# A change to a kernel

A Trainium2 kernel in Tile. Each change is traced through the code before it is run; then its result is given, and at the end why.

## The inputs

From the reference program:

~~~python
D_MODEL = 1024
BATCH = 1
SEQ = 1024
DEPTH = 1
DEC_BATCH = 8
DEC_SEQ = 4
PAST_LEN = 8192
PAGE_SIZE = 128
D_CONV = D_MODEL // 2
CONV_W = 31
HEAD_SIZE = 64
D_RWKV = D_MODEL
N_HEADS_RWKV = D_RWKV // HEAD_SIZE
LORA_DECAY = 64
LORA_AAA = 64
LORA_GATE = 160
D_FF = 3 * D_MODEL
FFN_CONV_W = 3
N_BRANCH = 2
D_RW_IN = 3 * D_RWKV + LORA_DECAY + LORA_AAA + LORA_GATE
D_IN = 2 * D_CONV + D_RW_IN + N_BRANCH * D_MODEL
RMS_EPS = 1e-6
LN_EPS = 1e-5
GN_EPS = 64e-5
kernel_name = "hybrid_conformer_rwkv7_convffn_step"
_first_inputs = setup_inputs
_narrow_inputs = setup_inputs
~~~

The reference program's inputs, by name, type and shape:

~~~text
x_prompt: float32 [1, 1024, 1024]
x_sample: float32 [8, 4, 1024]
state_conv: float32 [1, 8, 30, 512]
state_shift: float32 [1, 8, 3360]
state_wkv: float32 [1, 8, 16, 64, 64]
state_ffn: float32 [1, 8, 2, 6144]
norm_mix_g: float32 [1, 1024]
w_in: float32 [1, 1024, 6432]
conv_dw_w: float32 [1, 31, 512]
conv_dw_b: float32 [1, 512]
conv_ln_g: float32 [1, 512]
conv_ln_b: float32 [1, 512]
w_conv_out: float32 [1, 512, 1024]
rw_mu: float32 [1, 3360]
rw_w0: float32 [1, 1024]
rw_w2: float32 [1, 64, 1024]
rw_a0: float32 [1, 1024]
rw_a2: float32 [1, 64, 1024]
rw_g2: float32 [1, 160, 1024]
rw_k_k: float32 [1, 1024]
rw_k_a: float32 [1, 1024]
rw_r_k: float32 [1, 16, 64]
rw_ln_g: float32 [1, 1024]
rw_ln_b: float32 [1, 1024]
w_rw_out: float32 [1, 1024, 1024]
w_mix_out: float32 [1, 1024, 1024]
norm_ffn_g: float32 [1, 1024]
w_up: float32 [1, 1024, 6144]
ffn_dw_w: float32 [1, 3, 6144]
ffn_dw_b: float32 [1, 6144]
w_down: float32 [1, 3072, 1024]
norm_final_g: float32 [1024]
~~~

## The kernel

This version passes the check below. Parts that the changes do not touch are left out, as marked.

~~~python
import math
from contextlib import ExitStack
import concourse.bass as bass
import concourse.tile as tile
from concourse import mybir
F32 = mybir.dt.float32
F32R = mybir.dt.float32r
I32 = mybir.dt.int32
AF = mybir.ActivationFunctionType
ALU = mybir.AluOpType
AX = mybir.AxisListType
PSUM = bass.MemoryType.PSUM
DRAM = bass.MemoryType.DRAM
T = 1056
TP = 1024
NB = 3
BW = 352
D = 1024
# ... lines 19 to 22 left out
NSH = 27
DF = 3072
CW = 31
DEC = math.exp(-0.5)
class Net:
    def __init__(self, tc, a, o):
        self.tc, self.nc, self.a, self.o = tc, tc.nc, a, o
        self.clock = 0.0
    def pool(self, es, name, bufs=1, **kw):
        return es.enter_context(self.tc.tile_pool(name=name, bufs=bufs, **kw))
# ... lines 33 to 42 stand in the diff
        return hi, lo
    def mm(self, out, l, r, start, stop):
        self.nc.tensor.matmul(out, l, r, start=start, stop=stop)
        n = 1
# ... lines 47 to 61 left out
    def project_g(self, w, x, nk, evac, m=128):
        (wh, wl), (xh, xl) = w, x
        for b in range(NB):
            ps = self.pm.tile([128, 512], F32, tag="mm", name="mm")
            s = slice(b * BW, (b + 1) * BW)
            for k in range(nk):
                self.mm3(ps[:m, :BW], (wh[:, k, :m], wl[:, k, :m]), (xh[:, k, s], xl[:, k, s]),
                         k == 0, k == nk - 1)
                if k < nk - 1:
                    yield 0
            evac(b, s, ps[:m, :BW])
            yield 0
    def project(self, *a, **k):
        self.run(self.project_g(*a, **k))
    def split_tok(self, b, ps, prompt, sample):
        t0 = b * BW
        n = min(TP - t0, BW)
        prompt(t0, n, ps[:, :n])
        if n < BW:
            sample(ps[:, n:BW].rearrange("p (b t) -> p b t", t=4))
    def build(self):
        with ExitStack() as es:
            self.cp = self.pool(es, "const")
            self.dr = self.pool(es, "scratch", space=DRAM)
            self.hp = self.pool(es, "h")
# ... lines 87 to 94 stand in the diff
                    xs, w0 = self.load_in(e)
                    self.norm_in(e, xs)
# ... lines 97 to 102 stand in the diff
    def consts(self, e):
        nc, a = self.nc, self.a
        cp = self.cp
        self.ident = cp.tile([128, 128], F32, name="ident")
# ... lines 107 to 118 left out
        for nm, v in (("rms", 1e-6), ("ln", 1e-5), ("gn", 64e-5)):
# ... lines 120 to 123 left out
        groups = [
            [("norm_mix_g", rows(one("norm_mix_g"))), ("mu", rows(one("rw_mu")[0:3328])),
             ("mu_l", one("rw_mu")[3328:3360].rearrange("(j p) -> j p", j=1)),
             ("w0", rows(one("rw_w0"))), ("a0", rows(one("rw_a0"))), ("k_k", rows(one("rw_k_k"))),
             ("k_a", rows(one("rw_k_a"))), ("r_k", rows(a["rw_r_k"].rearrange("l h n -> (l h n)"))),
# ... lines 129 to 139 left out
        for gi, g in enumerate(groups):
# ... lines 141 to 149 left out
    def turn(self, gi):
        nc = self.nc
        st, n, g = self.groups[gi]
        ps = self.pw_tile()
        nc.tensor.transpose(ps[:, :n], st[:n, :], self.ident[:n, :n])
        dst = self.cp.tile([128, n], F32, name=f"par{gi}")
# ... lines 156 to 160 left out
        if gi == 0:
            mu, k_a = dst[:, 8:8 + NSH], self.par["k_a"]
# ... lines 163 to 165 left out
            self.oka = self.cp.tile([128, 8], F32, name="oka")
            nc.vector.tensor_scalar(out=self.oka, in0=k_a, scalar1=-1.0, scalar2=1.0, op0=ALU.mult, op1=ALU.add)
            self.nkk = self.cp.tile([128, 8], F32, name="nkk")
            nc.vector.tensor_scalar(out=self.nkk, in0=self.par["k_k"], scalar1=-1.0, scalar2=None, op0=ALU.mult)
    def col(self, nm, j):
        return self.par[nm][:, j:j + 1]
    TOK = [(i * 128, 128) for i in range(8)] + [(1024, 32)]
# ... lines 173 to 189 left out
    def norm_in(self, e, xts):
# ... lines 191 to 194 left out
        for g in range(3):
            xs = []
            ss = sums[:, 3 * g:3 * g + 3]
            for q in range(3):
                t0, n = self.TOK[3 * g + q]
# ... lines 200 to 202 left out
            for q in range(3):
                t0, n = self.TOK[3 * g + q]
# ... lines 205 to 209 left out
            c0 = xs[0][1]
# ... lines 211 to 220 left out
    def mixer_a(self, w0):
        nc, a = self.nc, self.a
        w_in = a["w_in"][0]
# ... lines 224 to 227 left out
        self.done = set()
# ... lines 229 to 234 left out
        self.d_rkv = two("d_k"), two("d_r"), two("d_v")
# ... lines 236 to 271 left out
    def T4(self, nm):
        return self.t4.tile([128, 1056], F32, tag="t4", name=nm)
    def conv_start(self, e):
# ... lines 275 to 277 left out
        hs = []
# ... lines 279 to 283 left out
    def conv_proj(self, cv, i, w=None):
        nc, a = self.nc, self.a
        cp, hs, us = cv
        w_in, h = a["w_in"][0], (self.hH, self.hL)
        sg, u = (cp.tile([128, 1056], F32, tag=x, name=x) for x in ("sg", "cu"))
        v = cp.tile([128, 8, 34], F32, tag="us", name="us")
        ps = self.pw_tile()
# ... lines 291 to 297 left out
        def ev(b, s, ps):
            def prompt(t0, n, p):
                nc.vector.tensor_tensor(out=u[:, 30 + t0:30 + t0 + n], in0=p, in1=sg[:, t0:t0 + n], op=ALU.mult)
            def sample(p):
                nc.vector.tensor_tensor(out=v[:, :, 30:34], in0=p, in1=sg[:, TP:T].rearrange("p (b t) -> p b t", t=4), op=ALU.mult)
            self.split_tok(b, ps, prompt, sample)
        yield from self.project_g(w, h, 8, ev)
        us[i] = (sg, u, v)
    def conv_taps(self, cv, i):
        nc = self.nc
        cp, hs, us = cv
# ... lines 309 to 317 left out
        pr = self.T4("cpr")[:, 0:8 * 4 * CW].rearrange("p (b t w) -> p b t w", b=8, w=CW)
# ... lines 319 to 324 left out
        ps = self.pw_tile()
# ... lines 326 to 338 left out
    def ln_block(self, b):
        nc = self.nc
        W = self.LNW
# ... lines 342 to 350 left out
        ps = self.pw_tile()
# ... lines 352 to 356 left out
        ps = self.pw_tile()
# ... lines 358 to 360 left out
        for i in range(4):
            nc.scalar.activation(out=C[:, i], in_=C[:, i], func=AF.Identity, scale=self.col("cln_g", i), bias=self.col("cln_b", i))
        nc.scalar.activation(out=Q, in_=C, func=AF.Tanh, scale=0.5)
        nc.vector.scalar_tensor_tensor(out=C, in0=Q, scalar=1.0, in1=C, op0=ALU.add, op1=ALU.mult)
        nc.sync.dma_start(out=self.d_cs[:, :, s], in_=C)
    def conv_in(self):
        nc = self.nc
        self.e_sg.close()
        self.cvp = self.pool(self.e_sg, "conv", side="right")
        self.cs = [self.cvp.tile([128, 4, T], F32R, name=f"cs{x}") for x in "HL"]
        for b in range(NB):
            s = slice(b * BW, (b + 1) * BW)
            c = self.cvp.tile([128, 4, BW], F32, tag="cs", name="cs", bufs=2)
            nc.sync.dma_start(out=c, in_=self.d_cs[:, :, s])
            h, l = (t[:, :, s] for t in self.cs)
            nc.scalar.activation(out=h, in_=c, func=AF.Copy, scale=0.5)
            nc.vector.scalar_tensor_tensor(out=l, in0=c, scalar=0.5, in1=h.bitcast(F32), op0=ALU.mult, op1=ALU.subtract)
    def conv_out(self, i):
        nc, a = self.nc, self.a
        job = lambda i: self.wjob(a["w_conv_out"][0][:, i * 128:(i + 1) * 128], 4)
        w = job(0) if i == 0 else self.cw
        ga = self.cvp.tile([128, T], F32, tag="ga", name="ga", bufs=2)
# ... lines 383 to 385 left out
        yield from self.project_g(w, self.cs, 4, lambda b, s, ps: nc.vector.scalar_tensor_tensor(
            out=ga[:, s], in0=ga[:, s], scalar=1.0, in1=ps, op0=ALU.add, op1=ALU.mult))
        nc.sync.dma_start(out=self.d_ma[i], in_=ga)
    def gate(self, i, x):
        nc = self.nc
        c0 = ZG + x * D + i * 128
        w = self.wjob(self.a["w_in"][0][:, c0:c0 + 128])
        dst = (self.d_ga, self.d_gb)[x][i]
        g = self.T4("gt")
        yield from self.project_g(w, (self.hH, self.hL), 8,
                                  lambda b, s, ps: nc.scalar.activation(out=g[:, s], in_=ps, func=AF.Tanh, scale=0.5))
        nc.sync.dma_start(out=dst, in_=g[:, :T])
    def rkv_tile(self, j, n):
        nc = self.nc
        jj = (8, 0, 16)[n] + j
        t = self.T4("krv"[n])
        c0 = ZR + jj * 128
        yield from self.shifted(self.wjob(self.a["w_in"][0][:, c0:c0 + 128]), jj, t)
        nc.sync.dma_start(out=self.d_rkv[n][j // 2][:, j % 2], in_=t)
        self.done.add(("rkv", j, n))
    def shift_state(self):
        nc, a = self.nc, self.a
        with ExitStack() as e2:
            shp = self.pool(e2, "shp")
            ss = shp.tile([8, 3360], F32, name="ss8")
# ... lines 411 to 418 left out
    def shifted(self, w, j, out, m=128):
        nc = self.nc
        om, mu = self.omu[:m, j:j + 1], self.par["mu"][:m, j:j + 1]
        bc = self.bcol[:m, j]
        add = lambda o, i: nc.vector.scalar_tensor_tensor(out=o, in0=i, scalar=mu, in1=o, op0=ALU.mult, op1=ALU.add)
        def ev(b, s, ps):
            t0 = b * BW
            nc.scalar.activation(out=out[:m, s], in_=ps, func=AF.Copy, scale=om)
            n = min(TP - t0, BW)
            add(out[:m, t0 + 1:t0 + n], ps[:, 0:n - 1])
            if b:
                add(out[:m, t0:t0 + 1], bc[:, b - 1:b])
            if n == BW:
                nc.vector.tensor_copy(out=bc[:, b:b + 1], in_=ps[:, n - 1:n])
            else:
                x = out[:m, TP:T].rearrange("p (b t) -> p b t", t=4)
                z = ps[:, n:BW].rearrange("p (b t) -> p b t", t=4)
                add(x[:, :, 1:4], z[:, :, 0:3])
                add(x[:, :, 0], self.shT[:m, j])
                nc.vector.tensor_copy(out=self.shcol[:m, j, 0:1], in_=ps[:, n - 1:n])
                nc.vector.tensor_copy(out=self.shcol[:m, j, 1:9], in_=z[:, :, 3])
        yield from self.project_g(w, (self.hH, self.hL), 8, ev, m)
    def lora_weights(self, es):
        nc, a = self.nc, self.a
        lp = self.pool(es, "lora_w")
        def wl(nm, load):
            raw = self.T4("lw")[:, 0:D]
            load(raw)
            hi = lp.tile([128, D], F32R, name=f"l_{nm}h")
            return raw, hi
        w2, a2, g2 = a["rw_w2"][0], a["rw_a2"][0], a["rw_g2"][0]
        def dup(src):
            def load(raw):
                nc.sync.dma_start(out=raw[0:64], in_=src)
                nc.sync.dma_start(out=raw[64:128], in_=src)
            return load
        WL = AL = lp.tile([128, D], F32R, name="l_wal")
        raw, WH = wl("w", dup(w2))
        nc.scalar.activation(out=WH, in_=raw, func=AF.Copy)
        nc.gpsimd.tensor_tensor(out=WL[0:64], in0=raw[0:64], in1=WH[0:64].bitcast(F32), op=ALU.subtract)
        yield
        raw, AH = wl("a", dup(a2))
        nc.scalar.activation(out=AH, in_=raw, func=AF.Copy)
        nc.gpsimd.tensor_tensor(out=AL[64:128], in0=raw[64:128], in1=AH[64:128].bitcast(F32), op=ALU.subtract)
        yield
        QL = lp.tile([128, D], F32R, name="l_ql")
        raw, QH = wl("g", lambda raw: nc.sync.dma_start(out=raw, in_=g2[0:128]))
        nc.scalar.activation(out=QH, in_=raw, func=AF.Copy)
        nc.gpsimd.tensor_tensor(out=QL, in0=raw, in1=QH.bitcast(F32), op=ALU.subtract)
        yield
        def g3(raw):
            for i in range(3):
                nc.sync.dma_start(out=raw[32 * i:32 * (i + 1)], in_=g2[128:160])
        raw, RH = wl("r", g3)
        RT = self.wp.tile([128, 8, 128], F32R, tag="whi", name="whi").rearrange("p a b -> p (a b)")
        nc.scalar.activation(out=RH[0:64], in_=raw[0:64], func=AF.Copy)
        nc.scalar.activation(out=RT[64:96], in_=raw[64:96], func=AF.Copy)
        nc.gpsimd.tensor_tensor(out=RH[64:96], in0=raw[64:96], in1=RT[64:96].bitcast(F32), op=ALU.subtract)
# ... lines 477 to 479 left out
        nc.vector.memset(rst[:, 0:TP].rearrange("p (c t) -> p c t", t=64)[:, :, 0], 0.0)
        nc.vector.memset(rst[:, TP:T].rearrange("p (c t) -> p c t", t=4)[:, :, 0], 0.0)
        self.lw = (WH, AH, WL, QH, QL, RH, rst)
    def lora_in(self, es):
        nc, a = self.nc, self.a
        w_in = a["w_in"][0]
# ... lines 486 to 509 left out
        self.lo = (XW, XA, GH, GL, G1)
    def lora_out(self, j):
# ... lines 512 to 516 left out
        sg = self.T4("ls")[:, :T]
# ... lines 518 to 540 left out
        for t, dst in ((cum, self.d_cum), (al, self.d_alr), (go, self.d_gout)):
            nc.sync.dma_start(out=dst[j // 2][:, j % 2], in_=t)
    def wkv_consts(self):
# ... lines 544 to 552 left out
        for p in range(4):
# ... lines 554 to 557 left out
            for q in range(2):
# ... lines 559 to 561 left out
                nc.gpsimd.tensor_tensor(
                    out=x.rearrange("p (b t) -> p b t", t=4), in0=x.rearrange("p (b t) -> p b t", t=4),
                    in1=r.rearrange("p (b o) -> p b o", o=1).to_broadcast([32, 8, 4]), op=ALU.mult)
# ... lines 565 to 578 left out
    def rstd(self, sm, src, n, scale, eps):
        nc = self.nc
        return self.rsqrt([sm.tile([128, n], F32, tag=f"r{x}{n}", name=f"r{x}") for x in "vyt"], src, scale, eps)
    def rsqrt(self, tiles, src, scale, eps):
        nc = self.nc
        v, y, t = tiles
        nc.vector.tensor_scalar(out=v, in0=src, scalar1=scale, scalar2=eps, op0=ALU.mult, op1=ALU.add)
        nc.vector.tensor_scalar(out=y.bitcast(I32), in0=v.bitcast(I32), scalar1=1, scalar2=None, op0=ALU.logical_shift_right)
        nc.vector.tensor_scalar(out=y.bitcast(I32), in0=y.bitcast(I32), scalar1=-1.0, scalar2=float(0x5F3759DF),
                                op0=ALU.mult, op1=ALU.add)
        for _ in range(3):
            nc.vector.scalar_tensor_tensor(out=t, in0=y, scalar=-0.5, in1=y, op0=ALU.mult, op1=ALU.mult)
# ... lines 591 to 597 stand in the diff
        self.t2_left = self.T2N
        self.want = 0
        self.t_stage = {}
        self.st, self.pr, self.ch = {}, {}, {}
        with ExitStack() as e:
            self.t4 = self.pool(e, "t4b", 2)
            self.t2 = self.pool(e, "t2", self.T2N)
            self.e_sg = ExitStack()
            self.sg = self.pool(self.e_sg, "stage", 3, side="right")
            self.ln = self.pool(e, "lanes", 1)
            self.sm = self.pool(e, "small", 2)
            sp = self.pool(e, "samples")
            self.sG, self.sQK = (sp.tile([128, 4, 64], F32, name=x) for x in ("sG", "sQK"))
# ... lines 611 to 615 left out
            self.d_bv = [self.dr.tile([128, 2, TP], F32, name=f"d_bv{i}") for i in range(ND // 2)]
            self.drive([self.s_chain(), self.s_comb(), self.s_stage(), self.s_norm(), self.s_prep(), self.s_samples(), self.s_ln(), self.s_y(), self.s_shift()],
                       self.fillers())
            self.e_sg.close()
    NH = 2 * ND
    def drive(self, streams, fill):
        live = [[g, 0.0] for g in streams]
        more = True
        while live:
# ... lines 625 to 635 left out
            wait = next(x[0], None)
            if wait is None:
                live = [y for y in live if y is not x]
            else:
                x[1] = self.clock + wait
# ... lines 641 to 643 left out
    def wait(self, *keys):
        while not all(k in self.done for k in keys):
            yield self.POLL
    def take(self, n, rank=0):
        if rank == 2:
            self.want = n
        while self.t2_left < n + (0 if rank else self.want):
# ... lines 651 to 653 left out
        self.t2_left -= n
    def s_chain(self):
        for n in range(self.NH):
            yield from self.wait(("comb", n))
            yield from self.chain(n)
            self.done.add(("chain", n))
    def s_stage(self):
        for n in range(self.NH):
            yield from self.wait(("prep", n))
            yield self.W_STAGE
            yield from self.stage(n)
            self.done.add(("stage", n))
            self.t_stage[n] = self.clock
    def s_comb(self):
        for n in range(self.NH):
            yield from self.wait(("stage", n))
            yield max(0, self.t_stage[n] + self.TINV - self.clock)
            yield from self.combine(n)
            self.done.add(("comb", n))
    def s_norm(self):
        for n in range(self.NH):
            yield from self.wait(("chain", n))
            yield from self.take(3, 1)
            yield from self.group_norm(n)
            self.done.add(("gn", n))
            self.t2_left += 3
# ... lines 680 to 692 stand in the diff
            yield from self.take(n)
            yield from g
            self.t2_left += n
        for g in range(2):
            for j in range(4 * g, 4 * g + 4):
                yield from self.wait(("prep", j // 2 * 4 + self.SQ[j // 2]))
# ... lines 699 to 702 left out
            self.done.add(("steps", g))
        for j in range(4, 8):
            yield from one(self.samples_state(j), 3)
    def s_ln(self):
        for b in range(self.NLN):
            yield from self.wait(("chain", b))
            yield from self.take(2)
            yield from self.ln_block(b)
            self.t2_left += 2
        self.done.add("ln")
    def s_y(self):
        nc = self.nc
        yield from self.wait("gates", ("rkv", ND - 1, 2))
        for J in range(ND // 2):
            j = slice(2 * J, 2 * J + 2)
            for q in range(5):
                yield from self.wait(("gn", 4 * J + q) if q < 4 else ("steps", J // 2))
            qs = [q for q in range(4) if ("y", 4 * J + q) not in self.done]
            bl = ([slice(256 * qs[0], 256 * qs[-1] + 256)] if qs else []) + [slice(TP, T)]
            if qs and qs[-1] == 3:
                bl = [slice(256 * qs[0], T)]
            for s in bl:
                y = self.hL[:, j, s].bitcast(F32)
                nc.sync.dma_start(out=y, in_=self.d_y[J][:, :, s])
                n = 1 + (s.stop - s.start) // 600
                w = (s.stop - s.start) // n
                for i in range(n):
                    s1 = slice(s.start + i * w, s.start + (i + 1) * w)
                    self.y_split(j, s1, self.hL[:, j, s1].bitcast(F32))
            yield 6000
    def s_shift(self):
        nc = self.nc
        yield from self.wait(*[("rkv", j, x) for j in range(ND) for x in range(3)])
# ... lines 736 to 750 left out
    def fillers(self):
# ... lines 752 to 756 left out
        while gates or tiles or conv:
# ... lines 758 to 762 left out
            elif gates and due():
                yield from self.gate(*gates.pop(0))
                if not gates:
                    self.done.add("gates")
# ... lines 767 to 770 left out
    def T2(self, shape, nm):
# ... lines 772 to 774 left out
        t = self.t2.tile([128, 576], F32, tag="t2", name=nm)
# ... lines 776 to 781 left out
    def pc_tile(self):
        return self.pw.tile([128, 512], F32, tag="c", name="c", bufs=1)
    def prep(self, n):
        nc = self.nc
        J, q = divmod(n, 4)
        smp = q == self.SQ[J]
        W = 288 if smp else 256
        k, cum, alr, r, v = (self.T2([128, 2, W], x) for x in ("k", "cum", "alr", "r", "v"))
        for t, d in ((k, self.d_rkv[0]), (cum, self.d_cum), (alr, self.d_alr), (r, self.d_rkv[1]), (v, self.d_rkv[2])):
            nc.sync.dma_start(out=t[:, :, 0:256], in_=d[J][:, :, 256 * q:256 * q + 256])
            if smp:
                nc.sync.dma_start(out=t[:, :, 256:288], in_=d[J][:, :, TP:T])
        P = self.T2([128, 520], "P")
        PP = P.rearrange("p (u c t) -> p u c t", u=2, t=65)
        PS_ = self.sm.tile([128, 2, 8, 5], F32, tag="PS", name="PS", bufs=1) if smp else None
        ch = lambda t: t[:, :, 0:256].rearrange("p u (c t) -> p u c t", t=64)
        sp = lambda t: t[:, :, 256:288].rearrange("p u (b t) -> p u b t", t=4)
# ... lines 799 to 805 stand in the diff
            nc.scalar.activation(out=PS_[:, :, :, 1:5], in_=sp(cum), func=AF.Exp, scale=-DEC)
            nc.gpsimd.tensor_copy(out=self.sPC[:, 2 * J:2 * J + 2], in_=PS_[:, :, :, 4])
        nc.scalar.activation(out=cum, in_=cum, func=AF.Exp, scale=DEC)
        ip = cum
        kn = self.T2([128, 2, W], "kn")
        for u in range(2):
# ... lines 812 to 821 stand in the diff
            vs = self.sm.tile([128, 2, 32], F32, tag="vs", name="vs")
            bt4 = lambda t: t.rearrange("p u (b t) -> p u b t", t=4)
# ... lines 824 to 837 stand in the diff
                neg(nin[hs[x], o:8:2], ps[hs[o], 128 + x:136:2])
        m = 8
        if smp:
            for u in range(2):
                self.mm(ps[:, 32 * u:32 * u + 32], self.bones, t1[:, u, 256:288], True, True)
            neg(nin[:, 8:72], ps[:, 0:64])
            m = 72
        nc.vector.reciprocal(out=nin[:, :m], in_=nin[:, :m])
# ... lines 846 to 856 stand in the diff
        yield self.W_BV
        bv = t1
        for u in ([slice(0, 1), slice(1, 2)] if smp else [slice(0, 2)]):
# ... lines 860 to 863 left out
        nc.sync.dma_start(out=self.d_bv[J][:, :, 256 * q:256 * q + 256], in_=bv[:, :, 0:256])
        if smp:
            nc.gpsimd.tensor_copy(out=self.sbv[:, 2 * J % 4:2 * J % 4 + 2], in_=bv[:, :, 256:288])
            for x, t in enumerate((t2, km)):
# ... lines 868 to 880 stand in the diff
    TINV = 29750
    def stage(self, n):
        nc = self.nc
        E, BK, PC, nin, v = self.pr[n]
        LQ = self.sg.tile([128, 8, 128], F32, tag="LQ", name="LQ")
        for g in range(2):
            c4 = slice(4 * g, 4 * g + 4)
            for x in range(2):
                p, q = slice(64 * x, 64 * x + 64), slice(64 - 64 * x, 128 - 64 * x)
                ps = self.pw_tile()
                pv = ps.rearrange("p (c t) -> p c t", t=128)
                for c in range(4):
                    self.mm(pv[:, c], BK[p, 4 * g + c], E[x][p, 4 * g + c], True, True)
                nc.vector.tensor_tensor(out=LQ[p, c4, 0:64], in0=pv[p, :, 0:64],
                                        in1=nin[p, c4].rearrange("p (c o) -> p c o", o=1).to_broadcast([64, 4, 64]), op=ALU.mult)
                nc.gpsimd.memset(LQ[64 * x + 32:64 * x + 64, c4, 0:32], 0.0)
                nc.vector.tensor_tensor(out=LQ[p, c4, 64:128], in0=pv[p, :, 64:128],
                                        in1=self.tri[p, 1:2].to_broadcast([64, 4, 64]), op=ALU.mult)
                nc.vector.tensor_tensor(out=E[x][q, c4].rearrange("p c (q t) -> p c q t", q=2), in0=pv[q].rearrange("p c (q t) -> p c q t", q=2),
                                        in1=self.tri[q].rearrange("p (o q) t -> p o q t", o=1).to_broadcast([64, 4, 2, 64]), op=ALU.mult)
# ... lines 901 to 903 left out
        for x in range(2):
            for d in range(2):
                nc.sync.dma_start(out=dL[x, d].rearrange("c i j -> i c j"), in_=LQ[64 * x + 32 * d:64 * x + 32 * d + 32, :, 32 * d:32 * d + 32])
# ... lines 907 to 919 stand in the diff
            for d in range(2):
                p = 64 * x + 32 * d
                nc.sync.dma_start(out=LQ[p:p + 32, :, 32 * d:32 * d + 32],
# ... lines 923 to 929 left out
        yield from self.wait(*([("chain", n - 2)] if n > 1 else []))
        UV = self.sg.tile([128, 8, 2, 64], F32, tag="UV", name="UV", bufs=2)
        ps = self.pw_tile()
# ... lines 933 to 936 left out
        for o in range(2):
            for x in range(2):
                q = slice(64 - 64 * x, 128 - 64 * x)
                nc.scalar.activation(out=uv[q, :, o, x], in_=pv[64 * o:64 * o + 64, :, x], func=AF.Copy)
        self.st[n] = (E, LQ, BK, UV)
        self.t2_left += 1
    def combine(self, n):
        nc = self.nc
        E, LQ, BT, UV = self.st[n]
        D11 = self.sm.tile([128, 8, 32], F32, tag="D11", name="D11", bufs=1)
# ... lines 947 to 949 left out
        ps = self.pw_tile()
        pv = ps[:, 0:256].rearrange("p (c t) -> p c t", t=32)
        for x in range(2):
            p, q = slice(64 * x, 64 * x + 32), slice(64 * x + 32, 64 * x + 64)
            for c in range(8):
                self.mm(pv[q, c], LQ[p, c, 32:64], D11[p, c], True, True)
        for x in range(2):
            q = slice(64 * x + 32, 64 * x + 64)
# ... lines 958 to 968 left out
    def chain(self, n):
        nc = self.nc
        J, q = divmod(n, 4)
        E, LQ, BT, UV = self.st[n]
        PC, nin = self.pr[n][2:4]
        hs = [slice(0, 64), slice(64, 128)]
# ... lines 975 to 989 left out
        else:
            S0 = self.carry
            for x in range(2):
                nc.scalar.activation(out=UV[hs[x], 0:8:4, x], in_=two(S0)[hs[x]], func=AF.Copy)
            SP = scaled(lambda x: two(S0)[hs[x]], 0)
        Y = self.pw.tile([128, 512], F32, tag="y", name="y", bufs=1)
        yv = Y.rearrange("p (m x t) -> p m x t", m=4, x=2)
        yield 800
        for c in range(4):
            yo = lambda u, x: yv[hs[(c + x) % 2], 2 * u + c // 2, x]
            R = self.pc_tile()
            for u, x in ux:
                self.mm(at(R, u, x), E[x][:, 4 * u + c, 0:64], UV[:, 4 * u + c, x], True, True)
            R0 = self.sm.tile([128, 128], F32, tag="R0", name="R0")
            nc.vector.tensor_copy(out=R0, in_=R[:, :128])
            for u, x in ux:
                self.mm(yo(u, x), E[x][:, 4 * u + c, 64:128], UV[:, 4 * u + c, x], c == u == 0, False)
            yield self.LAT[0]
            U = self.pc_tile()
            for u, x in ux:
                self.mm(at(U, u, x), LQ[hs[x], 4 * u + c, 0:64], at(R0, u, x), True, True)
            for x in range(2):
                nc.vector.tensor_tensor(out=UV[hs[x], c:8:4, x], in0=two(U[:, :128])[hs[x]], in1=up(nin, c, x), op=ALU.mult)
            yield self.LAT[1]
            X = self.pc_tile()
            for u, x in ux:
                self.mm(at(X, u, x), BT[:, 4 * u + c, hs[x]], UV[:, 4 * u + c, x], True, True)
            if c < 3:
                dst = lambda u, x: UV[hs[x], 4 * u + c + 1, x]
            else:
                Sf = self.sm.tile([128, 128], F32, tag="Sf", name="Sf")
                dst = lambda u, x: at(Sf, u, x)
            for u, x in ux:
                nc.vector.scalar_tensor_tensor(out=dst(u, x), in0=at(X, u, x), scalar=PC[hs[x], 4 * u + c:4 * u + c + 1],
                                               in1=at(SP, u, x), op0=ALU.mult, op1=ALU.add)
            if c < 3:
                SP = scaled(lambda x: UV[hs[x], c + 1:8:4, x], c + 1)
            for u, x in ux:
                self.mm(yo(u, x), LQ[hs[x], 4 * u + c, 64:128], UV[hs[x], 4 * u + c, x], False, c == 3 and u == 1)
            if c < 3:
                yield self.LAT[2]
        self.carry = Sf
        self.Y = self.sm.tile([128, 512], F32, tag="Yev", name="Yev", bufs=1)
        nc.scalar.activation(out=self.Y, in_=Y, func=AF.Copy)
    LAT = (950, 1050, 1200)
    def group_norm(self, n):
        nc = self.nc
        J, q = divmod(n, 4)
        Y, Sf = self.Y, self.carry
        if q == 3:
# ... lines 1040 to 1045 left out
            nc.sync.dma_start(out=self.o["p_wkv"][0, 0, 4 * J:4 * J + 4].rearrange("h v k -> v h k"),
                              in_=so.rearrange("p (h k) -> p h k", h=4))
        s = slice(256 * q, 256 * q + 256)
        ld = []
        for d, x in ((self.d_bv, "bvl"), (self.d_gout, "gol")):
            ld.append(self.T2([128, 2, 256], x))
            nc.sync.dma_start(out=ld[-1], in_=d[J][:, :, s])
        yc = Y
        y1 = self.T2([128, 2, 256], "y1")
        g8 = lambda t: t.rearrange("p (g t) -> p g t", t=64)
        self.normed(g8(Y), g8(yc), sq=g8(y1.rearrange("p u t -> p (u t)")))
        yield self.W_GN
        ps = self.pw_tile()
        for m in range(4):
            self.tr(ps[:, m * 128:(m + 1) * 128], yc[:, m * 128:(m + 1) * 128], self.ident)
        pv, yv = ps.rearrange("p (u m o t) -> p u m o t", u=2, m=2, o=2), y1.rearrange("p u (m o t) -> p u m o t", m=2, o=2)
        for u in range(2):
            lg, lb = self.col("ln_g", 2 * J + u), self.col("ln_b", 2 * J + u)
            nc.scalar.activation(out=y1[0:64, u], in_=ps[0:64, 256 * u:256 * u + 256], func=AF.Identity, scale=lg[0:64], bias=lb[0:64])
            for o in range(2):
                nc.scalar.activation(out=yv[64:128, u, :, o], in_=pv[64:128, u, :, 1 - o], func=AF.Identity,
                                     scale=lg[64:128], bias=lb[64:128])
        for t, op in zip(ld, (ALU.add, ALU.mult)):
            nc.vector.tensor_tensor(out=y1, in0=y1, in1=t, op=op)
        if self.free():
            self.y_split(slice(2 * J, 2 * J + 2), s, y1)
            self.done.add(("y", n))
        else:
            nc.sync.dma_start(out=self.d_y[J][:, :, s], in_=y1)
    def free(self):
        return "gates" in self.done and ("rkv", ND - 1, 2) in self.done
    def y_split(self, j, s, y):
        nc = self.nc
        nc.scalar.activation(out=self.hH[:, j, s], in_=y, func=AF.Copy)
        nc.vector.tensor_tensor(out=self.hL[:, j, s], in0=y, in1=self.hH[:, j, s].bitcast(F32), op=ALU.subtract)
    def normed(self, y, yc, n=8, sq=None):
        nc = self.nc
        up = lambda t: t.rearrange("p (g o) -> p g o", o=1).to_broadcast([128, n, 64])
        mu = self.sm.tile([128, n], F32, tag=f"mu{n}", name="mu")
        nc.vector.tensor_reduce(out=mu, in_=y, axis=AX.X, op=ALU.add)
# ... lines 1086 to 1089 left out
        vs = self.sm.tile([128, n], F32, tag=f"vsum{n}", name="vsum")
        nc.vector.tensor_reduce(out=vs, in_=sq, axis=AX.X, op=ALU.add)
        rs = self.rstd(self.sm, vs, n, 1.0 / 64, 64e-5)
        nc.vector.tensor_tensor(out=yc, in0=yc, in1=up(rs), op=ALU.mult)
    def samples_in(self, j):
        nc, a = self.nc, self.a
        ARs, BKs, vs, PCs = self.ch[j]
        hs = [slice(0, 64), slice(64, 128)]
# ... lines 1098 to 1105 left out
        ps = self.pw_tile()
# ... lines 1107 to 1117 left out
        ps = self.pw_tile()
# ... lines 1119 to 1123 left out
        ps = self.pw_tile()
        self.tr(ps[:32, 0:128], vs, self.ident)
        self.tr(ps[:64, 128:256], f(BKs), self.ident)
        UV = self.sUV[:, j]
# ... lines 1128 to 1133 left out
        G = self.pw_tile()
# ... lines 1135 to 1161 left out
        ps = self.pw_tile()
# ... lines 1163 to 1190 left out
        ps = self.pw_tile()
# ... lines 1192 to 1223 left out
    def merge(self, mH, mL):
        nc, a = self.nc, self.a
        with ExitStack() as e:
            lp = self.pool(e, "mld", 2)
            for i in range(ND):
                w = self.wjob(a["w_rw_out"][0][:, i * 128:(i + 1) * 128])
                def ev(b, s, ps):
                    ma = lp.tile([128, BW], F32, tag="ma", name="ma")
                    nc.sync.dma_start(out=ma, in_=self.d_ma[i][:, s])
                    gb = lp.tile([128, BW], F32, tag="gb", name="gb")
                    nc.sync.dma_start(out=gb, in_=self.d_gb[i][:, s])
                    nc.vector.scalar_tensor_tensor(out=gb, in0=gb, scalar=1.0, in1=ps, op0=ALU.add, op1=ALU.mult)
                    nc.vector.tensor_tensor(out=gb, in0=gb, in1=ma, op=ALU.add)
                    nc.scalar.activation(out=mH[:, i, s], in_=gb, func=AF.Copy, scale=0.5)
                    nc.vector.scalar_tensor_tensor(out=mL[:, i, s], in0=gb, scalar=0.5, in1=mH[:, i, s].bitcast(F32),
                                                   op0=ALU.mult, op1=ALU.subtract)
# ... lines 1240 to 1255 left out
    def mix(self, xp, mH, mL, uH, uL, rs):
# ... lines 1257 to 1265 left out
        for i in range(ND):
# ... lines 1267 to 1281 left out
            def ev(b, s, ps):
                x = xT[:, s]
                nc.vector.tensor_tensor(out=x, in0=ps, in1=x, op=ALU.add)
                if i == 0:
                    nc.scalar.activation(out=ssum[:, s], in_=x, func=AF.Square)
                else:
                    sq = xp.tile([128, BW], F32, tag="sq", name="sq", bufs=1)
                    nc.scalar.activation(out=sq, in_=x, func=AF.Square)
                    nc.vector.tensor_tensor(out=ssum[:, s], in0=ssum[:, s], in1=sq, op=ALU.add)
                nc.scalar.activation(out=uH[:, i, s], in_=x, func=AF.Copy, scale=gk)
                nc.vector.scalar_tensor_tensor(out=uL[:, i, s], in0=x, scalar=gk, in1=uH[:, i, s].bitcast(F32),
                                               op0=ALU.mult, op1=ALU.subtract)
                if i == ND - 1 and b:
                    norm(b - 1)
# ... lines 1296 to 1307 left out
    G = 3
    def ffn(self, eu, uH, uL, rs):
        nc, a = self.nc, self.a
        G = self.G
# ... lines 1312 to 1331 left out
    def ffn_up(self, g, fp, cp, uH, uL, rs):
# ... lines 1333 to 1337 left out
        for x in range(2):
            c0 = x * DF + g * G * 128
            nc.sync.dma_start(out=st[x], in_=sf[:, c0:c0 + G * 128])
            so.append(cp.tile([18, G * 128], F32, tag="so", name="so"))
        out = []
        for n in range(G):
            i = g * G + n
            cu = []
            for x in range(2):
# ... lines 1347 to 1354 left out
                def ev(b, s, ps):
                    def prompt(t0, m, p):
                        nc.vector.tensor_tensor(out=u[:, 2 + t0:2 + t0 + m], in0=p, in1=rs[:, t0:t0 + m], op=ALU.mult)
                    def sample(p):
                        nc.vector.tensor_tensor(out=us[:, :, 2:6], in0=p, in1=rs[:, TP:T].rearrange("p (b t) -> p b t", t=4), op=ALU.mult)
                    self.split_tok(b, ps, prompt, sample)
                    if b == 0:
                        self.flush()
# ... lines 1363 to 1408 left out
    def wjob2(self, src, nk, lo_eng=None):
# ... lines 1410 to 1412 left out
        raw = v(self.rp.tile([128, 8, 128], F32, tag="wraw", name="wraw"))
        hi = v(self.wp.tile([128, 8, 128], F32R, tag="whi", name="whi"))
        lo = v(self.wp.tile([128, 8, 128], F32R, tag="wlo", name="wlo"))
# ... lines 1416 to 1419 left out
    def ffn_last(self, g, f, acc, room):
# ... lines 1421 to 1423 left out
        for h in range(4):
            raw = self.rp.tile([128, 8, 128], F32, tag="wraw", name="wraw")
            raw = raw.rearrange("p a b -> p (a b)")[:, :G * 256].rearrange("p (k c) -> p k c", c=256)
# ... lines 1427 to 1430 left out
        with ExitStack() as e:
            xp = self.pool(e, "fin", 2)
            last = None
            for t0, t1 in ((0, 3), (3, 6), (6, 9)):
                toks = self.TOK[t0:t1]
                c0 = toks[0][0]
# ... lines 1437 to 1457 left out
    def final(self, xp, acc, toks, ssum):
        nc = self.nc
        c0 = toks[0][0]
        ps = self.pw_tile()
        for q, (t0, n) in enumerate(toks):
# ... lines 1463 to 1471 left out
        for q, (t0, n) in enumerate(toks):
# ... lines 1473 to 1504 left out
    for name, shape in OUTS:
# ... lines 1506 to 1510 left out
~~~

## The check

Each version is built for the chip and then run in the instruction-level simulator with its race detector on. The run must end, and the outputs must be finite and agree with the reference within bounds. A version can fail by a data race, a semaphore race, a deadlock, NaN or inf, wrong values, a read of memory that it has not written, or a refusal by the build. The simulator fills memory that was never written with NaN and refuses most reads of bytes that still belong to an earlier tile. Tile gives a tile its slot at its first write; tiles of one tag take their slots in the order in which the code first writes them, while other ready work may be reordered; a deadlock over slots is found when the kernel is built. The race detector takes semaphore waits and drains, with what follows from them, as order. Queue order serves between TensorE's matmuls and transposes, except in the row-tile case below; on another engine it does not order a compute instruction's write after an earlier compute instruction's read, whatever the distance. It also counts as data races, when nothing orders them, two engines on one PSUM bank and 32-partition quadrant, reads included; two matmuls from different row tiles of one tiling mode into one bank and quadrant; and two Pool instructions in which different Q7 cores both read or both write the same 16 partitions, the cores being counted from each operand's start partition. A wait on an engine's compute instruction covers its earlier compute instructions. Most reads of SBUF or PSUM bytes last written under another tensor's name are refused, padding included.

## Change 1, to the kernel above

~~~diff
--- before.py
+++ after.py
@@ -33,10 +33,10 @@
     def wjob(self, src, nk=8, lo_eng=None):
         nc = self.nc
         m = src.shape[-1]
-        raw = self.rp.tile([128, 8, 128], F32, tag="wraw", name="wraw")
         hi = self.wp.tile([128, 8, 128], F32R, tag="whi", name="whi")
         lo = self.wp.tile([128, 8, 128], F32R, tag="wlo", name="wlo")
-        nc.sync.dma_start(out=raw[:, :nk, :m], in_=src.rearrange("(k p) c -> p k c", p=128))
+        raw = self.rp.tile([128, 8, 128], F32, tag="wraw", name="wraw") if self.rp else lo[:, :, :].bitcast(F32)
+        nc.sync.dma_start(out=(raw if self.rp else lo)[:, :nk, :m], in_=(src if self.rp else src.bitcast(F32R)).rearrange("(k p) c -> p k c", p=128))
         nc.scalar.activation(out=hi[:, :nk, :m], in_=raw[:, :nk, :m], func=AF.Copy)
         (lo_eng or nc.vector).tensor_tensor(
             out=lo[:, :nk, :m], in0=raw[:, :nk, :m], in1=hi[:, :nk, :m].bitcast(F32), op=ALU.subtract)
@@ -87,8 +87,8 @@
             self.hH = self.hp.tile([128, 8, T], F32R, name="hH")
             self.hL = self.hp.tile([128, 8, T], F32R, name="hL")
             self.wp = self.pool(es, "weights", 2)
-            with ExitStack() as e1:
-                self.rp = self.pool(e1, "wraw", 1)
+            with ExitStack() as e1, ExitStack() as er:
+                self.rp = self.pool(er, "wraw", 1)
                 with ExitStack() as e:
                     self.pm = self.pool(e1, "pm", 4, space=PSUM)
                     self.pw = self.pool(e1, "pw", 2, space=PSUM)
@@ -97,6 +97,8 @@
                 with ExitStack() as e:
                     self.t4 = self.pool(e, "t4", 8)
                     self.mixer_a(w0)
+                er.close()
+                self.rp = None
                 self.mixer_b()
             self.rp = self.pool(es, "wraw2", 2)
             self.tail()
@@ -591,7 +593,7 @@
             nc.vector.tensor_tensor(out=t, in0=t, in1=v, op=ALU.mult)
             nc.vector.scalar_tensor_tensor(out=y, in0=t, scalar=1.5, in1=y, op0=ALU.add, op1=ALU.mult)
         return y
-    T2N = 12
+    T2N = 14
     def mixer_b(self):
         nc, a = self.nc, self.a
         self.wkv_consts()
@@ -680,13 +682,13 @@
     def s_prep(self):
         for n in range(self.NH):
             k = [("rkv", j, x) for j in (n // 4 * 2, n // 4 * 2 + 1) for x in range(3)]
-            if n > 2:
-                k.append(("chain", n - 3))
             if n == 8 + self.SQ[2]:
                 k.append(("steps", 0))
             yield from self.wait(*k)
             yield from self.take(8, 2)
             yield from self.prep(n)
+            yield from self.wait(*([("chain", n - 3)] if n > 2 else []))
+            self.operands(n)
             self.done.add(("prep", n))
     def s_samples(self):
         def one(g, n):
@@ -799,7 +801,7 @@
         e8 = lambda t: t.rearrange("p (u c) t -> p u c t", u=2)
         nc.gpsimd.memset(PP[:, :, :, 0:1], 1.0)
         nc.scalar.activation(out=PP[:, :, :, 1:65], in_=ch(cum), func=AF.Exp, scale=-DEC)
-        PC = self.sm.tile([128, 8], F32, tag="PC", name="PC", bufs=3)
+        PC = self.sm.tile([128, 8], F32, tag="PC", name="PC", bufs=4)
         nc.scalar.copy(out=PC.rearrange("p (u c) -> p u c", u=2), in_=PP[:, :, :, 64])
         if smp:
             nc.gpsimd.memset(PS_[:, :, :, 0:1], 1.0)
@@ -812,10 +814,7 @@
             nc.scalar.activation(out=kn[:, u], in_=k[:, u], func=AF.Copy, scale=self.nkk[:, 2 * J + u:2 * J + u + 1])
         t1 = self.T2([128, 2, W], "t1")
         nc.scalar.activation(out=t1, in_=kn, func=AF.Square)
-        E = [self.sg.tile([128, 8, 128], F32, tag=f"E{x}", name=f"E{x}") for x in range(2)]
         hs = [slice(0, 64), slice(64, 128)]
-        for x, p in enumerate(hs):
-            nc.vector.tensor_tensor(out=e8(E[x])[p, :, :, 0:64], in0=ch(kn)[p], in1=PP[p, :, :, 0:64], op=ALU.mult)
         if smp:
             ARs = self.sm.tile([128, 2, 2, 32], F32, tag="ARs", name="ARs")
             BKs = self.sm.tile([128, 2, 2, 32], F32, tag="BKs", name="BKs")
@@ -824,14 +823,19 @@
             nc.gpsimd.tensor_tensor(out=bt4(ARs[:, :, 0]), in0=sp(kn), in1=PS_[:, :, :, 0:4], op=ALU.mult)
             nc.gpsimd.tensor_tensor(out=bt4(ARs[:, :, 1]), in0=sp(r), in1=PS_[:, :, :, 1:5], op=ALU.mult)
             nc.gpsimd.tensor_copy(out=vs, in_=v[:, :, 256:288])
-        t2 = kn
-        nc.vector.tensor_tensor(out=t2, in0=kn, in1=alr, op=ALU.mult)
+        nc.vector.tensor_tensor(out=alr, in0=alr, in1=k, op=ALU.mult)
+        t2, km = alr, k
+        for u in range(2):
+            j = 2 * J + u
+            nc.scalar.activation(out=k[:, u], in_=k[:, u], func=AF.Copy, scale=self.oka[:, j:j + 1])
+            nc.vector.scalar_tensor_tensor(out=k[:, u], in0=alr[:, u], scalar=self.col("k_a", j), in1=k[:, u], op0=ALU.mult, op1=ALU.add)
+            nc.scalar.activation(out=alr[:, u], in_=alr[:, u], func=AF.Copy, scale=self.nkk[:, j:j + 1])
         yield self.W_NIN
         ps = self.pw_tile()
         for u in range(2):
             for m in range(2):
                 self.mm(ps[:, 128 + 4 * u + 2 * m:130 + 4 * u + 2 * m], t1[:, u, 128 * m:128 * m + 128], self.bones[:, 0:128:64], True, True)
-        nin = self.sm.tile([128, 72], F32, tag="nin", name="nin", bufs=3)
+        nin = self.sm.tile([128, 72], F32, tag="nin", name="nin", bufs=4)
         neg = lambda o, i: nc.vector.tensor_scalar(out=o, in0=i, scalar1=-1.0, scalar2=-1e-24, op0=ALU.mult, op1=ALU.min)
         for o in range(2):
             for x in range(2):
@@ -846,11 +850,6 @@
         if smp:
             s2 = t2[:, :, 256:288]
             nc.vector.tensor_tensor(out=s2, in0=s2, in1=nin[:, 8:72].rearrange("p (u t) -> p u t", u=2), op=ALU.mult)
-        for u in range(2):
-            j = 2 * J + u
-            nc.scalar.activation(out=alr[:, u], in_=alr[:, u], func=AF.Identity, scale=self.col("k_a", j), bias=self.oka[:, j:j + 1])
-        nc.vector.tensor_tensor(out=alr, in0=alr, in1=k, op=ALU.mult)
-        km = alr
         for u in range(2):
             nc.vector.scalar_tensor_tensor(out=t1[:, u], in0=r[:, u], scalar=self.col("r_k", 2 * J + u), in1=km[:, u],
                                            op0=ALU.mult, op1=ALU.mult)
@@ -868,13 +867,24 @@
                 nc.gpsimd.tensor_tensor(out=BKs[:, :, x], in0=t[:, :, 256:288], in1=ip[:, :, 256:288], op=ALU.mult)
             for u in range(2):
                 self.ch[2 * J + u] = (ARs[:, u], BKs[:, u], vs[:, u], self.sPC[:, 2 * J + u])
+        self.pr[n] = (P, kn, r, t2, km, ip, PC, nin, v)
+        self.t2_left += 1
+    def operands(self, n):
+        nc = self.nc
+        P, kn, r, t2, km, ip, PC, nin, v = self.pr[n]
+        hs = [slice(0, 64), slice(64, 128)]
+        PP = P.rearrange("p (u c t) -> p u c t", u=2, t=65)
+        ch = lambda t: t[:, :, 0:256].rearrange("p u (c t) -> p u c t", t=64)
+        e8 = lambda t: t.rearrange("p (u c) t -> p u c t", u=2)
+        E = [self.sg.tile([128, 8, 128], F32, tag=f"E{x}", name=f"E{x}") for x in range(2)]
         BK = self.sg.tile([128, 8, 128], F32, tag="BK", name="BK")
         for x, p in enumerate(hs):
+            nc.vector.tensor_tensor(out=e8(E[x])[p, :, :, 0:64], in0=ch(kn)[p], in1=PP[p, :, :, 0:64], op=ALU.mult)
             nc.vector.tensor_tensor(out=e8(E[x])[p, :, :, 64:128], in0=ch(r)[p], in1=PP[p, :, :, 1:65], op=ALU.mult)
             nc.vector.tensor_tensor(out=e8(BK)[p, :, :, 64 * x:64 * x + 64], in0=ch(t2)[p], in1=ch(ip)[p], op=ALU.mult)
             nc.vector.tensor_tensor(out=e8(BK)[p, :, :, 64 - 64 * x:128 - 64 * x], in0=ch(km)[p], in1=ch(ip)[p], op=ALU.mult)
         self.pr[n] = (E, BK, PC, nin, v)
-        self.t2_left += 7
+        self.t2_left += 6
     W_NIN, W_BV, W_GN, W_STAGE = 6000, 8000, 12000, 0
     W_LN = 14000
     SQ = (1, 1, 2, 1)
@@ -907,13 +917,14 @@
         L = self.ln.tile([128, 32, 32], F32, tag="L", name="L")
         nc.sync.dma_start(out=L, in_=dL.rearrange("(o h) d c i j -> o (h d c) (i j)", o=1).to_broadcast([4, 32, 1024]))
         X = self.ln.tile([128, 8, 32], F32, tag="X", name="X")
-        tm = self.ln.tile([128, 8, 32], F32, tag="tm", name="tm")
+        tm = self.ln.tile([128, 80], F32, tag="tm", name="tm")
         nc.vector.tensor_copy(out=X, in_=self.x0)
         for s in range(31):
             a, m = s // 4 + 1, 31 - s
-            nc.vector.tensor_tensor(out=tm[:, :a, :m], in0=L[:, s:s + 1, s + 1:32].to_broadcast([128, a, m]),
+            tp = tm[:, :a * m].rearrange("p (a m) -> p a m", m=m)
+            nc.vector.tensor_tensor(out=tp, in0=L[:, s:s + 1, s + 1:32].to_broadcast([128, a, m]),
                                     in1=X[:, :a, s:s + 1].to_broadcast([128, a, m]), op=ALU.mult)
-            nc.vector.tensor_tensor(out=X[:, :a, s + 1:32], in0=X[:, :a, s + 1:32], in1=tm[:, :a, :m], op=ALU.add)
+            nc.vector.tensor_tensor(out=X[:, :a, s + 1:32], in0=X[:, :a, s + 1:32], in1=tp, op=ALU.add)
         for q in range(4):
             nc.sync.dma_start(out=dX[:, q].rearrange("a l t -> l a t"), in_=X[32 * q:32 * q + 32])
         for x in range(2):
~~~

### Trace

1. The hunks, in order.
 - `wjob`: `hi` and `lo` come first; `raw` is a "wraw" tile if `self.rp`, else `lo` viewed as F32. The load goes to `raw`, or to `lo` itself with `src.bitcast(F32R)`.
 - `build`: pool "wraw" moves to its own stack `er`, closed after `mixer_a`; then `self.rp = None` for `mixer_b`.
 - `T2N` 12 to 14.
 - `s_prep`: the wait for ("chain", n-3) moves after `prep(n)` and before the new `operands(n)`.
 - `prep`: PC and nin get 4 buffers; E and BK leave; t2 becomes `alr`, km becomes `k`, kn is kept.
 - `operands`: E and BK are built; credits are returned as 1, then 6.
 - `stage`: tm becomes `[128, 80]`, packed as a × m.

2. `wjob` order of tiles. Under `self.rp` set (`mixer_a`, `tail`), hi, lo and raw are each written once per job in one order per tag: raw by DMA, hi by ScalarE, lo by the subtract. Tags whi, wlo, wraw are separate, so asking for hi and lo earlier changes nothing, a slot being given at first write. This closes for `mixer_a`.

3. `wjob` with `self.rp` None: who reaches it? `mixer_b` runs `self.drive([...], self.fillers())`. `fillers` holds `yield from self.gate(*gates.pop(0))`, and `gate` holds `w = self.wjob(self.a["w_in"][0][:, c0:c0 + 128])`. With `gates` to do, the None branch is built at least once. `conv_out`'s job uses it too, with nk=4.

4. Values on that branch. `lo[:, :8, :128]` gets the raw weights; hi = round(raw) from `raw = lo[:, :, :].bitcast(F32)`; then the subtract writes lo from in0 = the same bytes and in1 = hi. It is element for element in place with equal step, so no element is read after being replaced. The activation reads lo before the subtract writes it, and the subtract needs hi, so the order follows from data. lo is one tile under one name. The arithmetic closes, if the DMA moves bits unchanged.

5. Is the DMA's operand legal for its queue? The line is `nc.sync.dma_start(out=(raw if self.rp else lo)[:, :nk, :m], in_=(... src.bitcast(F32R)).rearrange(...))`. In the None case, out has dtype F32R and in_ has dtype F32R. The dtypes look equal, so does this count as a plain copy? The Trainium skill's page "DMA: Bandwidth & Descriptors" states otherwise: a float32r source is read as float32, so a float32r destination is always a cast. Its table allows casts only on the GpSimd (SWDGE) queue, and says that the limit is enforced when the kernel is built. `nc.sync` is HWDGE. The bitcast of the source therefore does not help: it is taken as float32 against a float32r destination, a cast on the SP queue.

6. Does a printed line contradict this? `s_y` loads into hL, an F32R tile, by `y = self.hL[:, j, s].bitcast(F32)` and `nc.sync.dma_start(out=y, ...)`, a float32 destination. `conv_in` loads into an F32 tile. `lora_weights` loads into F32 tiles from `T4`. Among the printed lines no sync DMA has an F32R destination, so the new line is the first, and the suspicion holds.

7. Pool closing. "wraw" is opened after "weights"; t4's stack `e` has closed when `er.close()` runs, and pm and pw are PSUM. `tail` then gets `self.rp = self.pool(es, "wraw2", 2)`, as before. This closes on the printed lines; the interior of `mixer_a` is left out.

8. Space in `mixer_b`, per partition. Freed: raw 8·128·4 = 4096, tm 1024 − 320 = 704. Added: t2 2·576·4 = 4608, nin 72·4 = 288, PC 8·4 = 32. Net 4928 − 4800 = 128 bytes of growth before padding. The total of the pools cannot be formed from the printed lines, so this stays a small open risk.

9. tm. a = s//4+1, m = 31−s: s=0 gives 31, s=4 gives 2·27 = 54, s=8 gives 3·23 = 69, s=12 gives 4·19 = 76, s=16 gives 5·15 = 75, s=20 gives 6·11 = 66, s=30 gives 8·1. The largest is 76, within 80. Each add reads exactly the a·m just written. This closes.

10. Credits. `prep` takes 8: k, cum, alr, r, v, P, kn, t1. It returns 1 (t1, also bv) at its end, `operands` returns 6 (all but v), and `stage` returns 1. The sum is 8. While prep(n) waits for chain n−3 it holds 7, and v of n−1 may hold 1, leaving 6 of 14. Chain takes no t2 tile, so chain n−3 is not blocked by these credits. The stages it depends on take none either. `s_norm` uses rank 1 and needs 3, which fit. No cycle shows.

11. Slots of PC and nin. prep(4) writes the slot of n=0 while chain(1) may be unfinished. `operands(3)` has waited for ("chain", 0) before prep(4) starts, so the readers of n=0 are already in the code. Four buffers serve n−3 through n. This closes.

12. Slots of E and BK, 3 buffers in "stage": `operands(n)` writes after the wait for chain n−3, as the old code did. LQ and UV are unaffected. `hs`, `PP`, `ch` and `e8` are defined anew in `operands`, and `self.pr[n]` holds nine items before and five after, the five that `stage` unpacks. ("prep", n) is set after both calls. This closes.

13. Algebra. Old t2 = kn·alr = k·nkk·alr; new alr·k, later scaled by nkk per u: equal. Old km = (alr·k_a + oka)·k; new k·oka + (alr·k)·k_a: equal. km is formed before alr is scaled, by the order of the three lines in the loop. The t1 line and the samples' loop use km and t2 under their new names. kn stays intact for E and ARs. The sample columns are included because `k[:, u]` spans W. This closes on the printed lines; the four left out inside bv cannot be checked.

14. Weighing. The scheduling, credits, slots and algebra close, and the space change is 128 bytes. The F32R destination on the SP queue in `wjob` is met while the kernel is built, at the first gate or conv job of `mixer_b`, on every schedule. The forecast is that the build refuses the DMA as a cast on a hardware queue. The remaining doubt is whether the builder takes equal F32R dtypes as a plain copy.

Verdict before the run: the build refuses it (chance of passing: 22 in 100).

### Result

The version was refused by the build.

~~~text
ValueError: only gpsimd can initiate dmas that cast (dtypes that differ, or float32r to float32r), but attempted to cast in_=AP(tensor=DRamTensorHandle(name='w_in', shape=VecI64([1, 1024, 6432]), dtype=dt.float32r, base_partition=0, manual_sbuf_range=None, manual_base_name=None, donated_from=None), offset=2304, ap=[[6432, 128], [823296, 8], [1, 128]], const_val=None, runtime_checks=(), dep_tracking_offset=None) to out=AP(tensor=Tile(name='wlo_2875', shape=VecI64([128, 8, 128]), dtype=dt.float32r, base_partition=0, manual_sbuf_range=None, manual_base_name=None, donated_from=None), offset=0, ap=[[1024, 128], [128, 8], [1, 128]], const_val=None, runtime_checks=(), dep_tracking_offset=None)
  line 632, in drive: v = next(fill, None)
  line 764, in fillers: yield from self.rkv_tile(*tiles.pop(0))
  line 405, in rkv_tile: yield from self.shifted(self.wjob(self.a["w_in"][0][:, c0:c0 + 128]), jj, t)
  line 39, in wjob: nc.sync.dma_start(out=(raw if self.rp else lo)[:, :nk, :m], in_=(src if self.rp else src.bitcast(F32R)).rearrange("(k p) c -> p k c", p=128))
~~~

## Trying a fix

Step 5 found this fault. The message confirms it for `wlo_2875`, dtype float32r to float32r; its offset 2304 is 1024 + 10·128, reached through `rkv_tile` rather than `gate`. A repair must load as float32; `raw` already views `lo` so, and `lo` needs no copy.

~~~diff
--- before.py
+++ after.py
@@ -37,5 +37,5 @@
         lo = self.wp.tile([128, 8, 128], F32R, tag="wlo", name="wlo")
         raw = self.rp.tile([128, 8, 128], F32, tag="wraw", name="wraw") if self.rp else lo[:, :, :].bitcast(F32)
-        nc.sync.dma_start(out=(raw if self.rp else lo)[:, :nk, :m], in_=(src if self.rp else src.bitcast(F32R)).rearrange("(k p) c -> p k c", p=128))
+        nc.sync.dma_start(out=raw[:, :nk, :m], in_=src.rearrange("(k p) c -> p k c", p=128))
         nc.scalar.activation(out=hi[:, :nk, :m], in_=raw[:, :nk, :m], func=AF.Copy)
         (lo_eng or nc.vector).tensor_tensor(
~~~

Both sides of the load are now float32, the form in which `s_y` already loads into `hL`, so the cast refusal goes. The bytes still belong to `lo`, and copy and subtract follow by data. The refusal hid the rest of `mixer_b`: the larger `t2` pool grows the printed pools by about 128 bytes against an unseen total, and the split of `prep` has not been scheduled yet. Those risks remain, but the counts recounted in the trace favour a pass. Chance of passing: 72 in 100.

The patched version was refused by the build.

~~~text
DOES NOT COMPILE: [INTERNAL_ERROR] [NCC_INLA001] Unhandled exception with message: === BIR verification failed ===
Reason: Instruction output is consumed by FP32r matmult I-2882 but is not rounded to FP32r
Instruction: I-2876
Opcode: DMACopy
Instruction Source: (DMACopy: I-2876)Source Kernel "kernel:"File "kernel.py",line 39
Output index: 0
Argument AP:
Access Pattern: [[1024,128],[128,8],[1,128]]
Offset: 0
Memory Location: {wlo_2875}@SB<0,105952>(128x4096)#Internal DebugInfo: <wlo_2875||[128, 8, 128]>
[cut]
~~~

### A second try, on top of the first

The cast refusal is gone and the kernel now gets through `drive`, but the first patch fell short: its float32 view keeps the load inside an F32R tile. The message names DMACopy I-2876 of line 39, writing `wlo_2875`, [128, 8, 128] at offset 0, and says that FP32r matmult I-2882 consumes it unrounded. The subtract rewrites those bytes, yet the build does not credit that here. The change's `lo[:, :, :].bitcast(F32)` sets it off. A repair must stage raw weights in memory that no F32R matmul reads, without the closed 4096-byte pool. A "t4" tile has 1056 float32 columns for the 1024 needed, is open throughout `drive`, and serves `lora_weights` the same way; a new pool or a "t2" tile would cost space or credits.

~~~diff
--- before.py
+++ after.py
@@ -36,5 +36,5 @@
         hi = self.wp.tile([128, 8, 128], F32R, tag="whi", name="whi")
         lo = self.wp.tile([128, 8, 128], F32R, tag="wlo", name="wlo")
-        raw = self.rp.tile([128, 8, 128], F32, tag="wraw", name="wraw") if self.rp else lo[:, :, :].bitcast(F32)
+        raw = self.rp.tile([128, 8, 128], F32, tag="wraw", name="wraw") if self.rp else self.T4("wraw")[:, 0:D].rearrange("p (k c) -> p k c", c=128)
         nc.sync.dma_start(out=raw[:, :nk, :m], in_=src.rearrange("(k p) c -> p k c", p=128))
         nc.scalar.activation(out=hi[:, :nk, :m], in_=raw[:, :nk, :m], func=AF.Copy)
~~~

The DMA now writes an F32 tile, and `lo` is written only by the subtract, as F32R. No pool grows. The new risk is the two slots of "t4" in `mixer_b`: `raw` is free after the subtract, before `g` or `t` is first written in `gate` and `rkv_tile`, so one slot is held at a time per job and the order closes. Left-out fillers may use the tag too. Build-time scheduling was passed before; simulated races and values remain unseen. Chance of passing: 76 in 100.

The patched version passed the check.

The run confirms that the `t4` staging passes the build and the simulated check; the patched version was not run on a chip. It cures the fault and keeps the closed pool and `T2N = 14`, giving up only the load into `lo`, for turns on two `t4` slots. "A repair must stage raw weights in memory that no F32R matmul reads" is too broad: `s_y` loads into `hL`, which F32R matmuls in `gate` read.

## Why change 1 failed

The deciding rule is in the first message and on the Trainium skill's page "DMA: Bandwidth & Descriptors": a float32r source is read as float32, so a float32r destination always casts, and only GpSimd may start a cast.

The second message adds a rule of the build, met here by the DMA from `w_in` into `lo`: its output, which an FP32r matmult consumes, has to be rounded to FP32r. A DMA through a float32 view rounds nothing, and the in-place subtract after it did not satisfy the build for `lo`.

In `wjob` before the change, `raw` was always its own F32 tile, `hi` was written only by ScalarE and `lo` only by the subtract.

On a chip. The build refuses this version, so no program exists and nothing reaches a chip.

The trace in hindsight. The forecast was right, and step 5 decided it with the real rule; step 6 found no printed sync DMA with an F32R destination before the change, which stands.

Step 14 is false in one detail: "at the first gate or conv job of `mixer_b`". The message shows the refusal in `rkv_tile`, called by `fillers`. The doubt whether equal F32R dtypes count as a plain copy is settled: they do not. Step 4 closed the arithmetic of the in-place split, but not the build's demand that this DMA's output into `lo`, which an FP32r matmult reads, be rounded, which the first try met.

The recounts hold: 4928 − 4800 = 128 bytes, the largest a·m is 76, and credits 1 + 6 + 1 = 8. Step 10's "leaving 6 of 14" is too high: `s_prep` waits for no `stage`, so v of n−3 and n−2 may be held as well as v of n−1, which leaves 4 before what `s_samples` and `s_ln` hold. Steps 7, 10 and 13 rested partly on left-out lines. The patched version passed with these hunks in it, so its space, slots, credits and values hold in the check, though no run tested a hunk alone.

To carry over. When a change makes a DMA land directly in a float32r tile, check the queue that issues it: a float32r destination counts as a cast even from a float32r source, and only GpSimd may start one. A float32 view of the tile avoids the cast, but the build may still refuse it where a float32r matmul reads the tile, because the DMA does not round.
